# A change to a kernel

A Trainium2 kernel in raw Bass. Each change is traced through the code before it is run; then its result is given, and at the end why.

## The inputs

From the reference program:

~~~python
D_MODEL = 1024
BATCH = 1
SEQ = 256
DEPTH = 2
DN_HEADS = 8
DN_DK = 128
DN_DV = 128
DN_CONV = 4
DN_CHUNK = 64
SB_HEADS = 8
SB_DH = 64
SB_BLOCK = 128
D_FF = 3584
N_EXPERTS = 8
TOP_K = 2
MOE_BLOCK = 128
EPS = 1e-6
N_DENSE = (DEPTH + 1) // 2
N_MOE = DEPTH // 2
N_BRANCH = 2
DN_QK = DN_HEADS * DN_DK
DN_V = DN_HEADS * DN_DV
SB_W = SB_HEADS * SB_DH
_WIDTHS = (2 * DN_QK + DN_V, DN_V, DN_HEADS, DN_HEADS, SB_W, SB_W, SB_W, N_BRANCH * D_MODEL)
IN_COLS = sum(_WIDTHS)
SPLIT_AT = tuple(int(s) for s in np.cumsum(_WIDTHS)[:-1])
DEPTH_2 = 1
N_MEM = 256
SSD_D_INNER = D_MODEL
SSD_HEAD_DIM = 64
SSD_HEADS = SSD_D_INNER // SSD_HEAD_DIM
SSD_GROUPS = 4
SSD_HEADS_PER_GROUP = SSD_HEADS // SSD_GROUPS
SSD_STATE = 128
SSD_CONV = 4
SSD_CHUNK = 128
SSD_CONV_DIM = SSD_D_INNER + 2 * SSD_GROUPS * SSD_STATE
DIL_PAIRS = ((128, 1), (512, 4), (2048, 16))
DIL_HEADS_PER_GROUP = 4
DIL_HEAD_DIM = 64
DIL_HEADS = len(DIL_PAIRS) * DIL_HEADS_PER_GROUP
MEM_HEADS = 4
OFF_Z = 0
def setup_inputs(seed=0):
    out = dict(first_inputs(seed))
    for name, value in second_inputs(seed + 1).items():
        if name != "x":
            out[name + "_2"] = value
    return out
def setup_inputs(seed=0):
    import zlib
    import numpy as np
    out = dict(_drawn_inputs(seed))
    spreads = {}
    factors = {'dn_out_norm': 2.702,
     'router_b': 3.534,
     'dil_q_norm_w_2': 5.625,
     'dil_k_norm_w_2': 4.982,
     'mem_norm_w_2': 5.187,
     'mem_q_norm_w_2': 7.384,
     'mem_k_norm_w_2': 6.007,
     'ssd_conv_b_2': 8.0,
     'ssd_d_2': 8.0,
     'ssd_norm_w_2': 5.355,
     'norm_ffn_w_2': 3.814}
    for name, (base, spread) in spreads.items():
        noise = np.random.default_rng([zlib.crc32(name.encode()), seed]).standard_normal(out[name].shape)
        drawn = base * np.exp(spread * noise) if base else spread * noise
        out[name] = __import__('jax').numpy.asarray(drawn.astype(out[name].dtype))
    for name, factor in factors.items():
        out[name] = (out[name] * factor).astype(out[name].dtype)
    return out
~~~

## The kernel

This version passes the check below. Parts that the changes do not touch are left out, as marked.

~~~python
from contextlib import ExitStack
import numpy as np
import concourse.bass as bass
from concourse import mybir
F32 = mybir.dt.float32
U32 = mybir.dt.uint32
I32 = mybir.dt.int32
F32R = mybir.dt.float32r
ALU = mybir.AluOpType
ACT = mybir.ActivationFunctionType
AX = mybir.AxisListType
P = 128
T = 256
TT = T // P
D = 1024
# ... lines 16 to 18 left out
R = 3
SLOT = 4096
# ... lines 21 to 23 left out
SBH = 8
FF = 3584
NE = 8
# ... lines 27 to 29 left out
Q0, K0, V0, Z0, SQ0, SK0, SV0, GD0, GS0 = 0, 8, 16, 24, 32, 36, 40, 44, 52
# ... lines 31 to 37 left out
ZZ0, XS0, BM0, CM0, DQ0, DK0, DV0, MQ0, G20 = 0, 8, 16, 20, 24, 30, 36, 42, 48
# ... lines 39 to 44 left out
NK = 128
# ... lines 46 to 78 left out
    at, off = {}, 0
    for n, v in cols.items():
        w = np.asarray(v).shape[1]
        at[n] = (off, w)
# ... lines 83 to 99 left out
    def __init__(self, eng, sem):
        self.eng, self.sem, self.n = eng, sem, 0
# ... lines 102 to 107 left out
        self.nc, self.ctx, self.a = nc, ctx, a
# ... lines 109 to 117 left out
        self.ps = ctx.enter_context(nc.psum_tensor("psum_all", [P, 8, 512], F32))
        self.issued = 0
    def sb(self, name, shape, dt=F32, ctx=None):
        return (ctx or self.ctx).enter_context(self.nc.sbuf_tensor(name, shape, dt))
# ... lines 122 to 158 left out
    def stage(self, name):
        return Stage(self, name)
class Stage:
    def __init__(self, k, name):
        self.k, self.name = k, name
    def __enter__(self):
        k = self.k
        self.ctx = ExitStack()
        self.sems = iter(k.banks[k.stage_no % 2])
        self.block = self.ctx.enter_context(k.nc.Block())
# ... lines 169 to 172 left out
    def signals(self, n):
        return [next(self.sems) for _ in range(n)]
    def clear_last(self, pool):
        for s in self.cleared:
            pool.sem_clear(s)
# ... lines 178 to 195 left out
        self.k, self.src, self.h, (self.scale, self.shift) = k, src, h, norm
# ... lines 197 to 201 left out
    def begin(self, signals, out):
        self.squared, self.summed, self.mean, self.root, self.inverse, self.normed, self.ready, self.made, self.split = signals
        self.out = out
# ... lines 205 to 214 left out
    def sums(self, pe):
        for c in range(KC):
            pe.wait_ge(self.squared, c // 2 + 1)
            mm = pe.matmul(self.out, self.k.ones, self.sq[:, c], start=(c == 0), stop=(c == KC - 1))
        mm.then_inc(self.summed, 1)
# ... lines 220 to 227 left out
        h, src, rs = self.h, self.src, self.rs
# ... lines 229 to 240 left out
def project(k, name, src, norm, parts, h, dest, ahead=R, conv=None, extra=None):
    H = 2
# ... lines 243 to 246 left out
        first = k.start[parts[0][0]]
        panels = [(k.start[group] + i, blk0 + 4 * i) for group, n, blk0 in parts for i in range(n)]
        n_all = len(panels)
        c0, cn, taps, bias = conv or (0, 0, None, None)
# ... lines 251 to 264 left out
            def _(pool):
                st.clear_last(pool)
# ... lines 267 to 367 left out
def row_bc(ap, n):
    return ap.unsqueeze(1).to_broadcast([ap.shape[0], n, ap.shape[1]])
def col_bc(ap, n):
    return ap.unsqueeze(2).to_broadcast([ap.shape[0], ap.shape[1], n])
def place_rows(ps, rows, p0=0):
# ... lines 373 to 383 left out
NPT = 5
# ... lines 385 to 387 left out
        rows = k.sb("param_rows", [P, NPT, P], ctx=ctx)
# ... lines 389 to 395 left out
            def _(pool):
                pool.memset(rows[:], 0.0).then_inc(rows_zero, 1)
# ... lines 398 to 458 left out
            def _(dve):
                dve.wait_ge(exp_a, 3)
                for n, i in ((DNH, 0), (DNH, 2), (SSH, 4)):
                    ins = dve.tensor_scalar(k.nega[0:n, i:i + 1], k.nega[0:n, i:i + 1], -1.0, None, ALU.mult)
                ins.then_inc(moved, 1)
class ModulationSums:
    def __init__(self, k, acc, buf, jobs, steps, bank=7):
        self.k, self.acc, self.buf, self.jobs, self.bank = k, acc, buf, jobs, bank
        self.upto = [sum(steps[:i]) for i in range(len(steps) + 1)]
        assert buf is None or self.upto[-1] == 4 * len(jobs)
        self.n_buf = 0 if buf is None else buf.shape[1]
    def begin(self, signals):
        self.made, self.turned, self.added, self.fixed, *self.arrived = signals
# ... lines 472 to 520 left out
FIRST_JOBS = 4
# ... lines 522 to 530 left out
            def _(pool):
                st.clear_last(pool)
            @block.sync
            def _(sp):
                k.issue(sp, g0 + FIRST_JOBS + R)
            @block.tensor
            def _(pe):
                for n in range(FIRST_JOBS):
                    part.column(pe, n)
# ... lines 540 to 548 left out
def rms(k, name, src, out, scale, shift=None, upto=0):
# ... lines 550 to 556 left out
            def _(pool):
                st.clear_last(pool)
            @block.scalar
            def _(act):
                for c in range(0, KC, 2):
                    act.activation(sq[:, c:c + 2], src[:, c:c + 2], ACT.Square).then_inc(squared, 1)
                act.wait_ge(mean, 1)
                act.activation(rs[:], rs[:], ACT.Sqrt).then_inc(root, 1)
            @block.tensor
            def _(pe):
                for c in range(KC):
                    pe.wait_ge(squared, c // 2 + 1)
                    mm = pe.matmul(half(k.ps, 0), k.ones, sq[:, c], start=(c == 0), stop=(c == KC - 1))
                mm.then_inc(summed, 1)
# ... lines 571 to 599 left out
            def _(pool):
                st.clear_last(pool)
# ... lines 602 to 660 left out
def unit_rows(k, name, blk0, n, rows, select, spread, factor, eps, weight=None, pairs=None):
    N = n // 2
    with ExitStack() as ctx:
        sq = k.sb(f"sq_{name}", [P, n, T], ctx=ctx)
        rs = k.sb(f"rs_{name}", [P, T], ctx=ctx)
        with k.stage(name) as st:
            block = st.block
            squared, summed, mean, root, inverse, spreaded, done, paired = st.signals(8)
            x = k.proj[:, blk0:blk0 + n]
            @block.gpsimd
            def _(pool):
                st.clear_last(pool)
                if pairs is not None:
                    pool.tensor_copy(pairs[:], col_bc(k.ident[0:rows, 0:rows], 64)).then_inc(paired, 1)
            @block.scalar
            def _(act):
                for i in range(N):
                    act.activation(sq[:, 2 * i:2 * i + 2], x[:, 2 * i:2 * i + 2], ACT.Square).then_inc(squared, 1)
                act.wait_ge(mean, 1)
                act.activation(rs[0:rows], rs[0:rows], ACT.Sqrt).then_inc(root, 1)
# ... lines 681 to 713 left out
def delta_rule(k, l):
    H = DNH
    SYS = [(c, hh) for c in range(TT) for hh in (0, 4)]
    with ExitStack() as ctx:
# ... lines 718 to 725 left out
        xi = k.h.rearrange("p b (j t) -> p (b j) t", j=2).rearrange("p (g e) t -> p g e t", g=4)
        xt = k.sb(f"invT{l}", [P, 4, 4, P], ctx=ctx)
# ... lines 728 to 732 left out
        with k.stage(f"delta_products{l}") as st:
            block = st.block
            turned, taken, multiplied, spread, decayed, chain, facs, facs_e, in_level, ends = st.signals(10)
            @block.gpsimd
            def _(pool):
                st.clear_last(pool)
            @block.sync
            def _(sp):
                sp.dma_start(level[:], k.a["table_level"].rearrange("p (n t) -> p n t", n=7)).then_inc(in_level, 16)
                sp.wait_ge(in_level, 16)
            @block.tensor
            def _(pe):
# ... lines 745 to 749 left out
                pe.wait_ge(taken, 8)
# ... lines 751 to 758 left out
            def _(dve):
# ... lines 760 to 762 left out
                dve.tensor_tensor(fac[:, 0], fac[:, 0], gcol[:, 0], ALU.subtract).then_inc(facs, 1)
                for g, (c, hh) in enumerate(SYS):
                    for e in range(4):
                        dve.scalar_tensor_tensor(decay[:, g, e], grow[:, hh + e, c * P:(c + 1) * P], gcol[:, c, hh + e:hh + e + 1],
                                                 k.neg_le, ALU.subtract, ALU.add).then_inc(spread, 1)
                dve.wait_ge(facs_e, 2)
                link(dve.tensor_tensor(fac[:, 1], fac[:, 1], bcol[:, 1], ALU.mult))
                for g, (c, hh) in enumerate(SYS):
                    dve.wait_ge(turned, g + 1)
                    dve.tensor_tensor(vb[:, g], k.ps[:, 4 + g, :].rearrange("p (e d) -> p e d", e=4), col_bc(bcol[:, c, hh:hh + 4], P), ALU.mult).then_inc(taken, 1)
                for g, (c, hh) in enumerate(SYS):
                    dve.wait_ge(turned, 4 + g + 1)
                    out = kd[:, g] if c == 0 else kb[:, g - 2]
                    dve.tensor_tensor(out, k.ps[:, g, :].rearrange("p (e d) -> p e d", e=4), col_bc(fac[:, c, hh:hh + 4], P), ALU.mult).then_inc(taken, 1)
# ... lines 777 to 786 left out
            def _(act):
                act.wait_ge(facs, 1)
                for c in range(2):
                    act.activation(fac[:, c], fac[:, c], ACT.Exp).then_inc(facs_e, 1)
                for g in range(4):
                    act.wait_ge(spread, 4 * g + 4)
                    act.activation(decay[:, g], decay[:, g], ACT.Exp).then_inc(decayed, 1)
# ... lines 794 to 871 stand in the diff
            def _(pool):
                st.clear_last(pool)
            @block.tensor
            def _(pe):
# ... lines 876 to 882 left out
                each(0, lambda g, e: xt[:, g, e], lambda g, e: vb[:, g, e]).then_inc(first, 1)
                each(2, lambda g, e: kb[:, g, e], lambda g, e: xt[:, 2 + g, e]).then_inc(first, 1)
                pe.wait_ge(first_out, 1)
                each(4, lambda g, e: kd[:, g, e], lambda g, e: v0[:, 0, g, e]).then_inc(second, 1)
                each(6, lambda g, e: v0[:, 0, g, e], lambda g, e: decay[:, g, e]).then_inc(second, 1)
                pe.wait_ge(first_out, 2)
                pe.wait_ge(second_out, 1)
                each(0, lambda g, e: xt[:, 2 + g, e], lambda g, e: vb[:, 2 + g, e],
                     (lambda g, e: nw[:, g, e], lambda g, e: s1[:, g, e])).then_inc(third, 1)
                pe.wait_ge(third_out, 1)
                each(2, lambda g, e: v0[:, 1, g, e], lambda g, e: decay[:, 2 + g, e],
                     (lambda g, e: s1[:, g, e], lambda g, e: k.proj[:, Q0 + 4 * g + e, P:T])).then_inc(fourth, 1)
            o4 = k.o[:, 0:8].rearrange("p (g e) t -> p g e t", g=2)
            @block.scalar
            def _(act):
                act.wait_ge(first, 1)
                act.activation(v0[:, 0], banks(0), ACT.Copy).then_inc(first_out, 1)
                act.wait_ge(first, 2)
                act.activation(nw, banks(2), ACT.Copy, scale=-1.0).then_inc(first_out, 1)
                act.wait_ge(second, 1)
                act.activation(s1, banks(4), ACT.Copy).then_inc(second_out, 1)
                act.wait_ge(third, 1)
                act.activation(v0[:, 1], banks(0), ACT.Copy).then_inc(third_out, 1)
                act.wait_ge(second, 2)
# ... lines 907 to 909 left out
    with ExitStack() as ctx:
        sq = k.sb(f"sq_out{l}", [P, 8, T], ctx=ctx)
        rs = k.sb(f"rs_out{l}", [P, T], ctx=ctx)
        with k.stage(f"delta_norm{l}") as st:
            block = st.block
            squared, summed, mean, root, inverse, spreaded, weighed, done = st.signals(8)
# ... lines 916 to 919 left out
            def _(pool):
                st.clear_last(pool)
# ... lines 922 to 929 left out
            def _(pe):
# ... lines 931 to 933 left out
                mm.then_inc(summed, 1)
# ... lines 935 to 940 left out
            def _(dve):
                dve.wait_ge(summed, 1)
                dve.tensor_scalar(rs[0:8], k.ps[0:8, 0, 0:T], 1.0 / P, EPS, ALU.mult, ALU.add).then_inc(mean, 1)
# ... lines 944 to 950 left out
def to_tokens(k, name, blk0, n, out):
    with k.stage(name) as st:
        turned, moved = st.signals(2)
        block = st.block
        @block.gpsimd
        def _(pool):
            st.clear_last(pool)
        @block.tensor
        def _(pe):
            for b in range(n):
                for i in range(TT):
                    mm = pe.transpose(place_rows(k.ps, P)[:, b, i * P:(i + 1) * P], k.proj[:, blk0 + b, i * P:(i + 1) * P], k.ident)
                mm.then_inc(turned, 1)
        @block.scalar
        def _(act):
# ... lines 966 to 1069 stand in the diff
    with ExitStack() as ctx:
        merged = k.sb(f"merged_{name}", [P, KC, T], ctx=ctx)
        tmp = k.sb(f"tmp_{name}", [P, KC, T], ctx=ctx)
        with k.stage(name) as st:
            block = st.block
            opened, made, taken, chain, out_made, out_taken = st.signals(6)
            @block.gpsimd
            def _(pool):
                st.clear_last(pool)
            @block.sync
            def _(sp):
                k.issue(sp, first + n_all + ahead)
            def gate_of(i):
                return k.proj[:, gates[i]:gates[i] + 8]
            @block.scalar
            def _(act):
                for i in range(len(parts)):
                    act.activation(gate_of(i), gate_of(i), ACT.Sigmoid).then_inc(opened, 1)
            def place(i, j):
# ... lines 1089 to 1095 stand in the diff
                    if wide:
                        total = sum(p[1] for p in panels)
                        if total > 4 or len(panels) > 1:
                            for g, kb in panels:
                                pe.wait_ge(k.loaded[g % R], k.value[g])
                        else:
                            pe.wait_ge(k.loaded[panels[0][0] % R], k.value[panels[0][0]])
                        for j in range(KC):
                            kdone = 0
# ... lines 1105 to 1111 stand in the diff
                    else:
                        for m, (g, _) in enumerate(panels):
                            pe.wait_ge(k.loaded[g % R], k.value[g])
# ... lines 1115 to 1121 stand in the diff
                for m in range(2):
                    g = wout + m
                    pe.wait_ge(k.loaded[g % R], k.value[g])
                    w = k.ring[:, g % R].rearrange("p (c n) -> p c n", c=KC)
                    for j in range(4):
                        for c in range(KC):
                            mm = pe.matmul(place(len(parts), 4 * m + j), w[:, c, j * P:(j + 1) * P], merged[:, c],
# ... lines 1129 to 1131 left out
            def _(dve):
                link = Chain(dve, chain)
                n_used = first
                for i, (panels, _) in enumerate(parts):
# ... lines 1136 to 1139 left out
                    if i == 0:
                        dve.tensor_tensor(merged[:], ps, gate_of(i), ALU.mult).then_inc(taken, 1)
                    else:
                        dve.wait_ge(taken, i)
                        link(dve.tensor_tensor(tmp[:], ps, gate_of(i), ALU.mult))
                        dve.tensor_tensor(merged[:], merged[:], tmp[:], ALU.add).then_inc(taken, 1)
# ... lines 1146 to 1152 left out
class DenseSwiglu:
    def __init__(self, k, tiles, signals, up_used, down_used, hidden_free, weight):
        self.k, self.weight = k, weight
# ... lines 1156 to 1159 left out
    def bound(self, pe, first):
        for b in range(4):
            mm = pe.matmul(self.k.ps[:, 4 + b, :], self.zero[:, 0:P], self.zero[:], start=first, stop=not first,
                           skip_group_check=True)
        return mm
    def products(self, pe, it):
# ... lines 1166 to 1179 left out
        for j in range(4):
            pe.wait_ge(self.hidden, it * 4 + (j + 2))
            for d in range(KC):
                mm = pe.matmul(self.acc[d], w2[:, j, d * P:(d + 1) * P], self.hid[:, j], start=False, stop=False,
                               skip_group_check=True)
# ... lines 1185 to 1213 left out
def ffn(k, norm, gate):
    F = FF // 512
    HALF = SLOT // 2
    with ExitStack() as ctx:
# ... lines 1218 to 1224 left out
        extra = ModulationSums(k, k.sb("modulation_sums_next", [P, FIRST_JOBS, 512], ctx=ctx), k.sb("modulation_rows", [P, 4, 2, 512], ctx=ctx),
# ... lines 1226 to 1238 left out
            def _(pool):
                st.clear_last(pool)
                pool.memset(zero[:], 0.0).then_inc(zeroed, 1)
# ... lines 1242 to 1384 left out
        tiles = (k.sb("moe_silu", [P, 4, T], ctx=ctx), k.sb("moe_hidden", [P, 4, T], ctx=ctx), k.sb("moe_zero", [P, 512], ctx=ctx))
# ... lines 1386 to 1616 left out
            def _(pool):
                st.clear_last(pool)
            @block.sync
            def _(sp):
                for q in range(2):
                    for h in range(2):
                        load_expert_up(k, sp, q, h, 0, 0)
                for h in range(2):
                    load_expert_down(k, sp, h, 0)
# ... lines 1626 to 1675 left out
            def _(pool):
                st.clear_last(pool)
# ... lines 1678 to 1731 left out
        mt = k.sb("memT", [P, KC, T], ctx=ctx)
# ... lines 1733 to 1738 left out
                def _(pool):
                    st.clear_last(pool)
                @block.sync
                def _(sp):
                    sp.dma_start(rows[:], k.a["mem_2"][0].rearrange("(i p) d -> p i d", p=P)).then_inc(in_mem, 16)
# ... lines 1744 to 1751 left out
                def _(act):
                    act.wait_ge(turned, 1)
                    act.activation(mt[:], place_rows(k.ps, P)[:, 0:KC], ACT.Copy).then_inc(moved, 1)
        k.proj = k.sb("mem_proj", [P, 12, T], ctx=ctx)
# ... lines 1756 to 1760 left out
            def _(pool):
                st.clear_last(pool)
            @st.block.scalar
            def _(act):
                act.activation(mk[:], k.proj[:, 0:6], ACT.Copy).then_inc(moved, 1)
# ... lines 1766 to 1770 left out
        def _(pool):
            st.clear_last(pool)
        @st.block.sync
        def _(sp):
            sp.dma_start(dst, k.a[name]).then_inc(in_table, 16)
            sp.wait_ge(in_table, 16)
# ... lines 1777 to 1793 left out
            def _(pool):
                st.clear_last(pool)
                pool.tensor_copy(pairs[:], col_bc(k.ident[0:MH, 0:MH], 64)).then_inc(paired, 1)
# ... lines 1797 to 1824 left out
    W = T + P
# ... lines 1826 to 1836 left out
            def _(pool):
                st.clear_last(pool)
# ... lines 1839 to 1856 left out
            def _(act):
                act.wait_ge(multiplied, 1)
                act.activation(cb[:], k.ps[:, 4:8, 0:W], ACT.Copy).then_inc(moved, 1)
# ... lines 1860 to 1865 left out
            def _(pool):
                st.clear_last(pool)
# ... lines 1868 to 1900 left out
                def take(b):
                    dve.wait_ge(out_ready, 2 * b + 2)
                    dve.scalar_tensor_tensor(k.o[:, b], k.proj[:, XS0 + b], k.col("ssd_d", b, 1), k.ps[:, 4 + b % 2, 0:T],
                                             ALU.mult, ALU.add).then_inc(out_taken, 1)
# ... lines 1905 to 1912 left out
            def _(act):
                for h in range(H):
                    act.wait_ge(placed, 3 * h + 3)
                    act.activation(dec[:, h % 4], dec[:, h % 4], ACT.Exp).then_inc(exped, 1)
# ... lines 1917 to 1926 left out
            def _(pool):
                st.clear_last(pool)
# ... lines 1929 to 1971 left out
        turn = k.sb("turns", [P, T], ctx=ctx)
# ... lines 1973 to 1979 left out
            def _(pool):
                st.clear_last(pool)
            @block.sync
            def _(sp):
                sp.dma_start(posi[:], k.a["positions_2"]).then_inc(in_pos, 16)
# ... lines 1985 to 2015 left out
            def _(act):
                act.wait_ge(angled, 1)
                act.activation(sn[:], sn[:], ACT.Sin).then_inc(sined, 1)
                act.activation(cs[:], cs[:], ACT.Sin).then_inc(sined, 1)
# ... lines 2020 to 2031 left out
            def _(pool):
                st.clear_last(pool)
            @block.tensor
            def _(pe):
                def first(n):
                    if n >= 2:
                        pe.wait_ge(maxed, n - 1)
                    score(pe, n, flat(2 * (n % 2))).then_inc(scored, 1)
# ... lines 2040 to 2109 left out
        vt = k.sb("dil_v", [P, TT, 6 * P], ctx=ctx)
# ... lines 2111 to 2159 left out
PEER_RAW, PEER_HIGH, QUAD = 6, 3, 4
# ... lines 2161 to 2170 left out
        self.ident, self.ones, self.iota = (k.sb(f"peer_{n}", [P, P], F32R, ctx=ctx) for n in ("ident", "ones", "iota"))
        def units(name, first, n, dt, shape=None):
# ... lines 2173 to 2178 left out
        self.first = units("peer_first", PEER_RAW, 2, F32, [P, 4, QUAD, NK])
        self.second = units("peer_second", PEER_RAW + 2, 2, F32, [P, 4, QUAD, NK])
# ... lines 2181 to 2183 left out
        self.rows = k.nc.alloc_sbuf_tensor_at("out_rows", [P, TT, D], F32, offset=k.h_at)
        self.at = grid_at + 64 * 1024
# ... lines 2186 to 2188 left out
        self.at = grid_at + 104 * 1024
# ... lines 2190 to 2201 left out
    def place(self, name, shape, dt=F32):
        t = self.k.nc.alloc_sbuf_tensor_at(name, shape, dt, offset=self.at)
        self.at += 4 * int(np.prod(shape[1:]))
        return t
    def load(self, sp, n):
        src = self.k.a["peer_down"][n] if n < NK else self.k.a["peer_up"][n - NK]
# ... lines 2208 to 2211 left out
    H = PH
    qt, kn, kt, sc = m.qt, m.kn, m.kt, m.sc
    with k.stage("peer_scores") as st:
        block = st.block
        in_keys, turned, moved, scored, scores_out, h_made, h_split = st.signals(7)
        @block.gpsimd
        def _(pool):
            st.clear_last(pool)
        @block.sync
        def _(sp):
            sp.dma_start(kn[:], k.a["peer_sub_keys_2"][0].rearrange("h c k d -> k (h c) d")).then_inc(in_keys, 16)
            for n in range(PEER_RAW):
                m.load(sp, n)
# ... lines 2225 to 2246 left out
        def _(dve):
            dve.wait_ge(h_made, 1)
            dve.tensor_tensor(m.h_low[:], k.h, m.h_high[:].bitcast(F32), ALU.subtract).then_inc(h_split, 1)
            for dst, src in ((m.ident, k.ident), (m.ones, k.ones), (m.iota, k.iota)):
                dve.tensor_copy(dst[:], src).then_inc(h_split, 1)
def peer_values(k, m):
    H = PH
# ... lines 2254 to 2257 left out
        block = st.block
        high_made, low_made, summed, gelued, chain, ranked, apart, exped, normed, chosen, turned, moved = st.signals(12)
        @block.gpsimd
        def _(pool):
            st.clear_last(pool)
        @block.sync
        def _(sp):
            for n in range(PEER_RAW, NK + PEER_RAW):
                sp.wait_ge(summed, n - PEER_RAW + 1)
                m.load(sp, n)
# ... lines 2268 to 2352 left out
            def take(n):
                side, i = divmod(n, TT)
                keys = ixf[:, i].rearrange("p (h c) r -> p h c r", c=2)[:, :, side, :].unsqueeze(2).to_broadcast([P, H, TOPK, TOPK])
                link(dve.tensor_tensor(hot[:], hot[:], keys, ALU.mult))
# ... lines 2357 to 2382 left out
    N = T // QUAD
    i1, g = m.lists[:, 0], m.lists[:, 1]
    with k.stage("peer_grid") as st:
        block = st.block
        apart, squared, made_first, made_second, multiplied, weighed = st.signals(6)
        @block.gpsimd
        def _(pool):
            st.clear_last(pool)
# ... lines 2391 to 2443 left out
def peer_mix(k, m, out):
    with ExitStack() as ctx:
        zrow = k.sb("zero_row", [1, P], ctx=ctx)
        with k.stage("peer_mix") as st:
            block = st.block
            zeroed, coef_high, coef_low, high_made, low_made, summed, out_done, moved, stored = st.signals(9)
# ... lines 2450 to 2452 left out
            def _(pool):
                st.clear_last(pool)
                pool.memset(zrow[:], 0.0).then_inc(zeroed, 1)
# ... lines 2456 to 2465 left out
            def bound(pe, first):
                for b in range(4):
                    mm = pe.matmul(k.ps[:, 4 + b, :], zrow[:], k.ones[0:1, 0:1].to_broadcast([1, 512]), start=first, stop=not first,
                                   skip_group_check=True)
# ... lines 2470 to 2513 left out
            def _(dve):
                for n in range(NK):
# ... lines 2516 to 2521 left out
                    dve.tensor_tensor(m.low[:, (NK + n) % PEER_RAW], m.raw[:, (NK + n) % PEER_RAW], m.high[:, (NK + n) % PEER_HIGH].bitcast(F32),
                                      ALU.subtract).then_inc(low_made, 1)
def setup(k):
# ... lines 2525 to 2527 left out
    k.ring = k.sb("weight_ring", [P, R, SLOT])
# ... lines 2529 to 2534 left out
    k.mod = k.sb("mod", [P, L, 48])
# ... lines 2536 to 2542 left out
    at = constants()[1]
# ... lines 2544 to 2547 left out
    k.ident, k.ones, k.tri_ge = table("ident"), table("ones"), table("tri_ge")
    k.neg_le, k.msk_lt, k.neg_lt = table("neg_le"), table("msk_lt"), table("neg_lt")
    k.iota, k.perm, k.inv = table("iota"), table("perm"), table("inv")
    k.pick, k.pick64, k.qk_scale, k.qk_eps = table("pick"), table("pick64"), table("qk_scale"), table("qk_eps")
    def col(name, i, n):
        tile, r0 = k.col_at[name]
# ... lines 2554 to 2580 left out
def program(nc, a, out):
    with ExitStack() as ctx:
# ... lines 2583 to 2585 left out
        for l in range(L):
            with ExitStack() as lc:
                if l == 0:
                    first_modulation(k)
                k.o = k.sb(f"branch_out{l}", [P, 16, T], ctx=lc)[:]
                k.proj = k.sb(f"projected{l}", [P, NBLK1, T], ctx=lc)[:]
                with ExitStack() as pc:
                    extra = ModulationSums(k, k.sb(f"modulation_sums{l}", [P, 2, 512], ctx=pc),
# ... lines 2594 to 2605 stand in the diff
            else:
                rms(k, f"norm_ffn{l}", k.xT, k.h, k.mod[:, l, 32:40], k.mod[:, l, 24:32])
                with ExitStack() as lc:
                    weight = k.sb("expert_weight", [P, NE, T], ctx=lc)
                    gathered = k.sb("expert_tokens", [P, NE, D], ctx=lc)
                    scatter = k.sb("expert_scatter", [P, NE, T], ctx=lc)
                    largest = k.sb("expert_largest", [1, 1], I32, ctx=lc)
                    router(k, weight, gathered, scatter, largest)
# ... lines 2614 to 2617 left out
def second_mixer(k):
    with ExitStack() as ctx:
# ... lines 2620 to 2622 left out
        k.proj = k.sb("projected2", [P, NBLK2, T], ctx=ctx)[:]
        project(k, "projections2", k.xT, (k.col("norm_mix_2", 0, 8), None), [("in2_a", 6, 0), ("in2_b", 12, 24)], k.h, k.proj,
                conv=(2, 4, "conv_2", "conv_b_2"))
        k.o = k.sb("branch_out2", [P, 16, T], ctx=ctx)[:]
        ssd(k)
# ... lines 2628 to 2635 stand in the diff
        peer_scores(k, m)
        peer_values(k, m)
        peer_grid(k, m)
        peer_mix(k, m, out)
_INS = ["x", "c", "ada_w", "ada_b", "norm_mix", "norm_ffn", "w_in", "conv_w", "dn_a_log", "dn_dt_bias", "dn_out_norm",
# ... lines 2641 to 2649 left out
    main, _, level, dil = constants()
# ... lines 2651 to 2654 left out
    given.update(table_main=main, table_level=level, table_dil=dil)
# ... lines 2656 to 2663 left out
~~~

## The check

Each version is built for the chip and then run in the instruction-level simulator with its race detector on. The run must end, and the outputs must be finite and agree with the reference within bounds. A version can fail by a data race, a semaphore race, a deadlock, NaN or inf, wrong values, a read of memory that it has not written, or a refusal by the build. The simulator fills memory that was never written with NaN and refuses most reads of bytes that still belong to an earlier tile.

## Change 1, to the kernel above

~~~diff
--- before.py
+++ after.py
@@ -794,78 +794,100 @@
                 act.activation(grow[:, :, P:T], grow[:, :, P:T], ACT.Exp).then_inc(ends, 1)
         mt = k.proj[:, V0:V0 + 8].rearrange("p b (j t) -> p (b j) t", j=2).rearrange("p (g e) t -> p g e t", g=4)
         px = k.proj[:, K0:K0 + 8].rearrange("p b (j t) -> p (b j) t", j=2).rearrange("p (g e) t -> p g e t", g=4)
+        sb = StickBreaking(k)
         with k.stage(f"delta_inverse{l}") as st:
             block = st.block
-            started, masked, right, copied, both, updated = st.signals(6)
+            masked, right, copied, both, updated = st.signals(5)
+            sb.begin(st.signals(14))
+            N = 28
+            LAST = N - 4
             def bank(b):
                 return k.ps[:, b, :].rearrange("p (e t) -> p e t", e=4)
+            def updates(n):
+                return 2 * n + 2 if n < LAST else 2 * LAST + n - LAST + 1
             @block.gpsimd
             def _(pool):
                 st.clear_last(pool)
             @block.vector
             def _(dve):
-                for g in range(4):
-                    for x in (xi, xt):
-                        dve.tensor_copy(x[:, g], row_bc(k.ident, 4)).then_inc(started, 1)
                 def mask(n):
                     if n >= 4:
                         dve.wait_ge(right, n - 4 + 1)
+                        dve.wait_ge(updated, updates(n - 4))
                     dve.tensor_tensor(mt[:, n % 4], lower[:, n % 4], row_bc(level[:, n // 4], 4), ALU.mult).then_inc(masked, 1)
                 for n in range(4):
                     mask(n)
-                dve.wait_ge(started, 8)
-                for n in range(28):
+                ident = row_bc(k.ident, 4)
+                for n in range(N):
                     g = n % 4
-                    dve.wait_ge(both, n + 1)
-                    if n >= 4:
-                        dve.wait_ge(updated, 2 * n - 8 + 2)
                     b = 2 + 2 * (g % 2)
-                    dve.tensor_tensor(xi[:, g], xi[:, g], bank(b), ALU.subtract).then_inc(updated, 1)
-                    dve.tensor_tensor(xt[:, g], xt[:, g], bank(b + 1), ALU.subtract).then_inc(updated, 1)
-                    if n + 4 < 28:
+                    if n < 4:
+                        dve.wait_ge(right, n + 1)
+                        dve.tensor_tensor(xi[:, g], ident, bank(g % 2), ALU.subtract).then_inc(updated, 1)
+                        dve.wait_ge(masked, n + 1)
+                        dve.tensor_tensor(xt[:, g], ident, mt[:, g], ALU.subtract).then_inc(updated, 1)
+                    else:
+                        dve.wait_ge(both, n - 4 + 1)
+                        dve.wait_ge(updated, updates(n - 4))
+                        if n < LAST:
+                            dve.tensor_tensor(xi[:, g], xi[:, g], bank(b), ALU.subtract).then_inc(updated, 1)
+                        dve.tensor_tensor(xt[:, g], xt[:, g], bank(b + 1), ALU.subtract).then_inc(updated, 1)
+                    if n + 4 < N:
                         mask(n + 4)
+                    sb.vector(dve, n)
             @block.tensor
             def _(pe):
-                pe.wait_ge(started, 8)
                 def right_product(n):
                     g = n % 4
                     pe.wait_ge(masked, n + 1)
                     if n >= 4:
-                        pe.wait_ge(updated, 2 * (n - 4) + 2)
-                    if n >= 2:
-                        pe.wait_ge(copied, n - 1)
+                        pe.wait_ge(updated, updates(n - 4))
+                    if n >= 6:
+                        pe.wait_ge(copied, n - 6 + 1)
+                    elif n >= 2:
+                        pe.wait_ge(updated, updates(n - 2))
                     for e in range(4):
-                        mm = pe.matmul(bank(g % 2)[:, e], mt[:, g, e], xi[:, g, e], start=True, stop=True)
+                        mm = pe.matmul(bank(g % 2)[:, e], mt[:, g, e], xi[:, g, e] if n >= 4 else k.ident, start=True, stop=True)
                     mm.then_inc(right, 1)
                 def both_products(n):
                     g = n % 4
-                    pe.wait_ge(copied, n + 1)
-                    if n >= 2:
-                        pe.wait_ge(updated, 2 * (n - 2) + 2)
+                    pe.wait_ge(copied, n - 4 + 1)
+                    if n >= 6:
+                        pe.wait_ge(updated, updates(n - 2))
                     b = 2 + 2 * (g % 2)
-                    for e in range(4):
-                        pe.matmul(bank(b)[:, e], xt[:, g, e], px[:, g, e], start=True, stop=True)
+                    if n < LAST:
+                        for e in range(4):
+                            pe.matmul(bank(b)[:, e], xt[:, g, e], px[:, g, e], start=True, stop=True)
                     for e in range(4):
                         mm = pe.matmul(bank(b + 1)[:, e], px[:, g, e], xt[:, g, e], start=True, stop=True)
                     mm.then_inc(both, 1)
-                for n in range(28 + 1):
-                    if n < 28:
+                sb.turn(pe)
+                for n in range(N + 1):
+                    if n < N:
                         right_product(n)
-                    if n >= 1:
+                    if n >= 5:
                         both_products(n - 1)
+                    sb.tensor(pe, n)
             @block.scalar
             def _(act):
-                for n in range(28):
-                    act.wait_ge(right, n + 1)
+                sb.values(act)
+                for n in range(N):
                     if n >= 4:
-                        act.wait_ge(both, n - 4 + 1)
-                    act.activation(px[:, n % 4], bank(n % 2), ACT.Copy).then_inc(copied, 1)
+                        act.wait_ge(right, n + 1)
+                        if n >= 8:
+                            act.wait_ge(both, n - 8 + 1)
+                        act.activation(px[:, n % 4], bank(n % 2), ACT.Copy).then_inc(copied, 1)
+                    sb.scalar(act, n)
+                sb.scalar(act, N)
         v0 = brow[:].rearrange("p h (j t) -> p (h j) t", j=2).rearrange("p (c g e) t -> p c g e t", c=2, g=2)
         s1 = xi[:, 0:2]
         nw = xi[:, 2:4]
         with k.stage(f"delta_outputs{l}") as st:
             block = st.block
             first, first_out, second, second_out, third, third_out, fourth = st.signals(7)
+            @block.sync
+            def _(sp):
+                k.issue(sp, k.start[f"up_dn{l}"] + R)
             def banks(b):
                 return k.ps[:, b:b + 2, :].rearrange("p g (e t) -> p g e t", e=4)
             @block.gpsimd
@@ -966,104 +988,104 @@
             act.wait_ge(turned, n)
             for i in range(TT):
                 act.activation(out[:, i].rearrange("p (b d) -> p b d", b=n), place_rows(k.ps, P)[:, 0:n, i * P:(i + 1) * P], ACT.Copy).then_inc(moved, 1)
-def stick_breaking(k, l):
+class StickBreaking:
     W = T + P
-    with ExitStack() as ctx:
-        vt = k.sb(f"sb_v{l}", [P, TT, 4 * P], ctx=ctx)
-        to_tokens(k, f"sb_turn{l}", SV0, 4, vt)
-        z = k.sb(f"sb_z{l}", [P, 4, W], ctx=ctx)
-        e = k.sb(f"sb_e{l}", [P, 4, W], ctx=ctx)
-        at = k.sb(f"sb_att{l}", [P, 2, W], ctx=ctx)
-        with k.stage(f"sb_heads{l}") as st:
-            block = st.block
-            scored, z_ready, act_chain, logged, dve_chain, summed_in, summed, shifted, attn, out_ready, out_taken = st.signals(11)
-            H = SBH
-            def diag(t):
-                return t.rearrange("p (i t) -> p i t", i=3)[:, 0:3:2, :]
-            @block.gpsimd
-            def _(pool):
-                st.clear_last(pool)
-            @block.tensor
-            def _(pe):
-                def score(h):
-                    if h >= 2:
-                        pe.wait_ge(z_ready, h - 1)
-                    rows, b = slice(64 * (h % 2), 64 * (h % 2) + 64), h // 2
-                    pe.matmul(k.ps[:, h % 2, 0:T], k.proj[rows, SK0 + b, 0:P], k.proj[rows, SQ0 + b, :], start=True, stop=True)
-                    pe.matmul(k.ps[:, h % 2, T:W], k.proj[rows, SK0 + b, P:T], k.proj[rows, SQ0 + b, P:T], start=True, stop=True).then_inc(scored, 1)
-                def later(h):
-                    pe.wait_ge(summed_in, h + 1)
-                    if h >= 2:
-                        pe.wait_ge(shifted, h - 1)
-                    o = k.ps[:, 2 + h % 2, :]
-                    s = e[:, h % 4]
-                    pe.matmul(o[:, 0:T], k.tri_ge, s[:, 0:T], start=True, stop=False, skip_group_check=True)
-                    pe.matmul(o[:, P:T], k.ones, s[:, T:W], start=False, stop=True, skip_group_check=True)
-                    pe.matmul(o[:, T:W], k.tri_ge, s[:, T:W], start=True, stop=True, skip_group_check=True).then_inc(summed, 1)
-                def mix(h):
-                    pe.wait_ge(attn, h + 1)
-                    if h >= 4 and h % 2 == 0:
-                        pe.wait_ge(out_taken, h // 2 - 1)
-                    r0 = 64 * (h % 2)
-                    o = k.ps[r0:r0 + 64, 4 + (h // 2) % 2, :]
-                    pe.matmul(o[:, 0:T], vt[:, 0, 64 * h:64 * h + 64], at[:, h % 2, 0:T], start=True, stop=False, skip_group_check=True)
-                    pe.matmul(o[:, P:T], vt[:, 1, 64 * h:64 * h + 64], at[:, h % 2, T:W], start=False, stop=True, skip_group_check=True).then_inc(out_ready, 1)
-                for i in range(H + 3):
-                    if i < H:
-                        score(i)
-                    if 0 <= i - 2 < H:
-                        later(i - 2)
-                    if 0 <= i - 3 < H:
-                        mix(i - 3)
-            @block.vector
-            def _(dve):
-                link = Chain(dve, dve_chain)
-                def first(h):
-                    dve.wait_ge(scored, h + 1)
-                    dve.tensor_scalar(z[:, h % 4], k.ps[:, h % 2, 0:W], 64 ** -0.5, None, ALU.mult).then_inc(z_ready, 1)
-                def second(h):
-                    dve.wait_ge(logged, h + 1)
-                    s = e[:, h % 4]
-                    link(dve.scalar_tensor_tensor(s, z[:, h % 4], 0.0, s, ALU.max, ALU.add))
-                    dve.tensor_tensor(diag(s), diag(s), row_bc(k.msk_lt, 2), ALU.mult).then_inc(summed_in, 1)
-                def third(h):
-                    dve.wait_ge(summed, h + 1)
-                    zz = z[:, h % 4]
-                    link(dve.tensor_tensor(zz, zz, k.ps[:, 2 + h % 2, 0:W], ALU.subtract))
-                    dve.tensor_tensor(diag(zz), diag(zz), row_bc(k.neg_lt, 2), ALU.add).then_inc(shifted, 1)
-                for i in range(H + 2):
-                    if i < H:
-                        first(i)
-                    if 0 <= i - 1 < H:
-                        second(i - 1)
-                    if 0 <= i - 2 < H:
-                        third(i - 2)
-            @block.scalar
-            def _(act):
-                link = Chain(act, act_chain)
-                def soft(h):
-                    act.wait_ge(z_ready, h + 1)
-                    if h >= 4:
-                        act.wait_ge(summed, h - 3)
-                    s = e[:, h % 4]
-                    link(act.activation(s, z[:, h % 4], ACT.Abs))
-                    link(act.activation(s, s, ACT.Exp, scale=-1.0))
-                    act.activation(s, s, ACT.Ln, bias=1.0).then_inc(logged, 1)
-                def weight(h):
-                    act.wait_ge(shifted, h + 1)
-                    if h >= 2:
-                        act.wait_ge(out_ready, h - 1)
-                    act.activation(at[:, h % 2], z[:, h % 4], ACT.Exp).then_inc(attn, 1)
-                def take(b):
-                    act.wait_ge(out_ready, 2 * b + 2)
-                    act.activation(k.o[:, 8 + b], k.ps[:, 4 + b % 2, 0:T], ACT.Copy).then_inc(out_taken, 1)
-                for i in range(H + 4):
-                    if i < H:
-                        soft(i)
-                    if 0 <= i - 2 < H:
-                        weight(i - 2)
-                    if i >= 4 and (i - 4) % 2 == 1:
-                        take((i - 4) // 2)
+    H = SBH
+    def __init__(self, k):
+        self.k = k
+        def tiles(s):
+            return k.ring[:, s, 0:self.H * self.W].rearrange("p (h w) -> p h w", h=self.H)
+        self.z, self.e, self.at = tiles(0), tiles(1), tiles(2)
+        self.vt = k.ring[:, 0, self.H * self.W:SLOT].rearrange("p (i w) -> p i w", i=TT)
+    def begin(self, signals):
+        (self.turned, self.valued, self.scored, self.z_ready, self.grown, self.logged, self.joined, self.summed_in, self.summed,
+         self.lowered, self.shifted, self.attn, self.mixed, self.taken) = signals
+    def bank(self, i):
+        return self.k.ps[:, 6 + i, :]
+    def turn(self, pe):
+        for i in range(TT):
+            for b in range(4):
+                mm = pe.transpose(self.bank(i)[:, b * P:(b + 1) * P], self.k.proj[:, SV0 + b, i * P:(i + 1) * P], self.k.ident)
+            mm.then_inc(self.turned, 1)
+    def values(self, act):
+        for i in range(TT):
+            act.wait_ge(self.turned, i + 1)
+            act.activation(self.vt[:, i], self.bank(i), ACT.Copy).then_inc(self.valued, 1)
+    def scores(self, pe, h):
+        k, W = self.k, self.W
+        if h < 2:
+            pe.wait_ge(self.valued, h + 1)
+        else:
+            pe.wait_ge(self.z_ready, h - 1)
+        rows, b = slice(64 * (h % 2), 64 * (h % 2) + 64), h // 2
+        o = self.bank(h % 2)
+        pe.matmul(o[:, 0:T], k.proj[rows, SK0 + b, 0:P], k.proj[rows, SQ0 + b, :], start=True, stop=True)
+        pe.matmul(o[:, T:W], k.proj[rows, SK0 + b, P:T], k.proj[rows, SQ0 + b, P:T], start=True, stop=True).then_inc(self.scored, 1)
+    def sums(self, pe, h):
+        k, W = self.k, self.W
+        pe.wait_ge(self.summed_in, h + 1)
+        if h >= 1:
+            pe.wait_ge(self.shifted, h)
+        o, s = self.bank(0), self.e[:, h]
+        pe.matmul(o[:, 0:T], k.tri_ge, s[:, 0:T], start=True, stop=False, skip_group_check=True)
+        pe.matmul(o[:, P:T], k.ones, s[:, T:W], start=False, stop=True, skip_group_check=True)
+        pe.matmul(o[:, T:W], k.tri_ge, s[:, T:W], start=True, stop=True, skip_group_check=True).then_inc(self.summed, 1)
+    def mix(self, pe, h):
+        j, W = h // 2, self.W
+        pe.wait_ge(self.attn, h + 1)
+        if j >= 1 and h % 2 == 0:
+            pe.wait_ge(self.taken, j)
+        r0 = 64 * (h % 2)
+        o = self.bank(1)[r0:r0 + 64, 0:T]
+        pe.matmul(o, self.vt[:, 0, 64 * h:64 * h + 64], self.at[:, h, 0:T], start=True, stop=False, skip_group_check=True)
+        pe.matmul(o[:, P:T], self.vt[:, 1, 64 * h:64 * h + 64], self.at[:, h, T:W], start=False, stop=True, skip_group_check=True).then_inc(self.mixed, 1)
+    def tensor(self, pe, n):
+        if n < self.H:
+            self.scores(pe, n)
+        if n >= 10 and n % 2 == 0 and (n - 10) // 2 < self.H:
+            self.sums(pe, (n - 10) // 2)
+        if n >= 13 and n % 2 == 1 and (n - 13) // 2 < self.H:
+            self.mix(pe, (n - 13) // 2)
+    def vector(self, dve, n):
+        k = self.k
+        def diag(t):
+            return t.rearrange("p (i t) -> p i t", i=3)[:, 0:3:2, :]
+        h = n - 8
+        if 0 <= h < self.H:
+            dve.wait_ge(self.logged, h + 1)
+            s = self.e[:, h]
+            dve.scalar_tensor_tensor(s, self.z[:, h], 0.0, s, ALU.max, ALU.add).then_inc(self.joined, 1)
+            dve.wait_ge(self.joined, h + 1)
+            dve.tensor_tensor(diag(s), diag(s), row_bc(k.msk_lt, 2), ALU.mult).then_inc(self.summed_in, 1)
+        h = (n - 9) // 2
+        if n % 2 == 1 and 0 <= h < self.H:
+            dve.wait_ge(self.summed, h + 1)
+            z = self.z[:, h]
+            dve.tensor_tensor(z, z, self.bank(0)[:, 0:self.W], ALU.subtract).then_inc(self.lowered, 1)
+            dve.wait_ge(self.lowered, h + 1)
+            dve.tensor_tensor(diag(z), diag(z), row_bc(k.neg_lt, 2), ALU.add).then_inc(self.shifted, 1)
+    def scalar(self, act, n):
+        k = self.k
+        h = n
+        if h < self.H:
+            s = self.e[:, h]
+            act.wait_ge(self.scored, h + 1)
+            act.activation(self.z[:, h], self.bank(h % 2)[:, 0:self.W], ACT.Copy, scale=64 ** -0.5).then_inc(self.z_ready, 1)
+            act.wait_ge(self.z_ready, h + 1)
+            act.activation(s, self.z[:, h], ACT.Abs).then_inc(self.grown, 1)
+            act.wait_ge(self.grown, 2 * h + 1)
+            act.activation(s, s, ACT.Exp, scale=-1.0).then_inc(self.grown, 1)
+        for h in range(3 * (n - 8), min(3 * (n - 8) + 3, self.H)) if n >= 8 else ():
+            act.wait_ge(self.grown, 2 * h + 2)
+            act.activation(self.e[:, h], self.e[:, h], ACT.Ln, bias=1.0).then_inc(self.logged, 1)
+        h = (n - 12) // 2
+        if n % 2 == 0 and 0 <= h < self.H:
+            act.wait_ge(self.shifted, h + 1)
+            act.activation(self.at[:, h], self.z[:, h], ACT.Exp).then_inc(self.attn, 1)
+        j = (n - 16) // 4
+        if n >= 16 and n % 4 == 0 and j < 4:
+            act.wait_ge(self.mixed, 2 * j + 2)
+            act.activation(k.proj[:, SQ0 + j], self.bank(1)[:, 0:T], ACT.Copy).then_inc(self.taken, 1)
 def branches(k, name, parts, gates, wout, gate, ahead=R):
     n_all = sum(len(p) for p, _ in parts) + 2
     first = parts[0][0][0][0]
@@ -1089,7 +1111,7 @@
                 return half(k.ps, 8 * (i % 2) + j)
             @block.tensor
             def _(pe):
-                for i, (panels, src0) in enumerate(parts):
+                for i, (panels, src) in enumerate(parts):
                     if i >= 2:
                         pe.wait_ge(taken, i - 1)
                     wide = panels[0][1]
@@ -1105,7 +1127,7 @@
                             for g, kb in panels:
                                 w = k.ring[:, g % R, 0:kb * D].rearrange("p (c n) -> p c n", c=kb)
                                 for c in range(kb):
-                                    mm = pe.matmul(place(i, j), w[:, c, j * P:(j + 1) * P], k.o[:, src0 + kdone],
+                                    mm = pe.matmul(place(i, j), w[:, c, j * P:(j + 1) * P], src[:, kdone],
                                                    start=(kdone == 0), stop=(kdone == total - 1))
                                     kdone += 1
                         mm.then_inc(k.used, len(panels))
@@ -1115,7 +1137,7 @@
                             w = k.ring[:, g % R].rearrange("p (c n) -> p c n", c=KC)
                             for j in range(4):
                                 for c in range(KC):
-                                    mm = pe.matmul(place(i, 4 * m + j), w[:, c, j * P:(j + 1) * P], k.o[:, src0 + c],
+                                    mm = pe.matmul(place(i, 4 * m + j), w[:, c, j * P:(j + 1) * P], src[:, c],
                                                    start=(c == 0), stop=(c == KC - 1))
                             mm.then_inc(k.used, 1)
                 pe.wait_ge(taken, len(parts))
@@ -2594,12 +2616,11 @@
                                            k.o.rearrange("p (u e) t -> p u (e t)", u=4).rearrange("p u (e n) -> p u e n", e=2),
                                            [(l, j) for j in range(FIRST_JOBS, 12)], [3, 2, 0, 0, 0, 0, 0, 0, 4, 4, 4, 4, 4, 4, 3])
                     project(k, f"projections{l}", k.xT, (k.mod[:, l, 8:16], k.mod[:, l, 0:8]), [(f"in_a{l}", 8, 0), (f"in_b{l}", 7, 32)],
-                            k.h, k.proj, conv=(0, 6, f"conv{l}", None), extra=extra)
+                            k.h, k.proj, ahead=0, conv=(0, 6, f"conv{l}", None), extra=extra)
                 delta_rule(k, l)
-                stick_breaking(k, l)
                 s = k.start
-                branches(k, f"branches{l}", [([(s[f"up_dn{l}"], None), (s[f"up_dn{l}"] + 1, None)], 0),
-                                             ([(s[f"up_sb{l}"], 4)], 8)], (GD0, GS0), s[f"out{l}"], k.mod[:, l, 16:24],
+                branches(k, f"branches{l}", [([(s[f"up_dn{l}"], None), (s[f"up_dn{l}"] + 1, None)], k.o[:, 0:8]),
+                                             ([(s[f"up_sb{l}"], 4)], k.proj[:, SQ0:SQ0 + 4])], (GD0, GS0), s[f"out{l}"], k.mod[:, l, 16:24],
                          0)
             if l == 0:
                 ffn(k, (k.mod[:, l, 32:40], k.mod[:, l, 24:32]), k.mod[:, l, 40:48])
@@ -2628,8 +2649,8 @@
         dilated(k)
         memory_attention(k, mk, mv)
         s = k.start
-        branches(k, "branches2", [([(s["br_ssd"], None), (s["br_ssd"] + 1, None)], 0), ([(s["br_dil"], 2)], 8),
-                                  ([(s["br_mem"], 3), (s["br_mem"] + 1, 3)], 10)], (G20, G20 + 8, G20 + 16), s["out2"], None)
+        branches(k, "branches2", [([(s["br_ssd"], None), (s["br_ssd"] + 1, None)], k.o[:, 0:8]), ([(s["br_dil"], 2)], k.o[:, 8:10]),
+                                  ([(s["br_mem"], 3), (s["br_mem"] + 1, 3)], k.o[:, 10:16])], (G20, G20 + 8, G20 + 16), s["out2"], None)
 def peer(k, out):
     with ExitStack() as ctx:
         m = PeerMemory(k, ctx)
~~~

### Trace

1. The hunks in order.
 - `delta_inverse`: drops `started`; takes 5 + 14 signals; level 0 is built from `k.ident`; `copied`/`both` now count from n = 4; the last level skips `xi`; `sb.*` calls are interleaved. PSUM banks 0-5 serve the inverse, 6-7 serve `sb`.
 - `delta_outputs`: new SP block, `k.issue(sp, k.start[f"up_dn{l}"] + R)`.
 - `stick_breaking` becomes class `StickBreaking`: tiles in `k.ring` slots 0-2, result into `k.proj[:, SQ0+j]`.
 - `branches`: an AP `src` replaces offset `src0`.
 - `program`: `ahead=0` in `project`; call sites pass APs.

2. Level 0 algebra. Formerly xi = xt = I, so right = mtᵀ, px = mtᵀ, and the updates were xi - mtᵀ and xt - mt. Now the matmul of `mt` with `k.ident` gives mtᵀ, `xi = ident - bank(g % 2)`, and `xt = ident - mt`. The values are the same. VectorE takes one PSUM input in the first and none in the second. `row_bc(k.ident, 4)` is [128,4,128], matching both partners.

3. Counts of `updated`. n = 0 gives 2 and n = 23 gives 48. n = 24..27 add one each: 49..52. `updates(24)` = 48 + 0 + 1 = 49, and `updates(27)` = 52. They agree. Does a skipped `xi` update leave a reader short? The right products for n = 24..27 read `xi` from n-4 = 20..23, which are updated. Afterwards `s1` and `nw` overwrite `xi`, and of the inverse the printed output products use only `xt`.

4. Banks 0 and 1. Right product n = 2..5 waits `updates(n - 2)`, whose VectorE read of that bank is complete. For n = 6 the wait is `copied` ≥ 1, and the first copy is n = 4. For n = 27 it is `copied` ≥ 22; copy 25 is number 22. The bank's last reader is covered every time.

5. Banks 2-5. `both_products(4)` waits `copied` ≥ 1 and finds banks 2,3 fresh; n = 5 finds 4,5 fresh. n = 6 waits `updates(4)` = 10, and n = 27 waits `updates(25)` = 50. VectorE waits `both` ≥ n-3, the number of `both_products(n)`. `px` rewritten by copy 8 waits `both` ≥ 1, which is n = 4's reader. `mask(n)` waits both PE (`right` ≥ n-3) and VectorE's own read (`updated`). No overlap remains.

6. Ring tiles. H·W = 8·384 = 3072 elements, and `vt` is 3072..4096 = 2·512, so it fits slot 0. Could a weight DMA still be landing there? `ahead=0` limits the request in `project` to its own panels, which are consumed in it. The next printed issue is in `delta_outputs`, after the inverse's block. It asks for R = 3 panels: `up_dn`, `up_dn+1`, `up_sb`. The body of `issue` and the panel list are left out; the requested end `first + n_all` is consistent with `up_dn` following. The modulation jobs in `project` have their own buffer, viewed over `k.o`. Later DMA writes against the ring's readers are separated by the stage boundary.

7. Are 19 signals available? The constructor of the banks is left out. The layer's `project` takes 9 for the norm and four plus `arrived` for the modulation, besides its own; the modulation buffer has 4 units. That suggests 17 plus its own, so 19 shows no visible shortage.

8. Values and scores. Transposes fill banks 6 and 7; ACT copies after `turned` 1 and 2. `scores(0)` waits `valued` 1 and `scores(1)` waits 2; `scores(2)` waits `z_ready` 1 and `scores(7)` waits 6. Each is the bank's previous reader. PE's `valued` ≥ 2 also covers `vt` for `mix`. The two score matmuls cover columns 0..383, all that ACT reads.

9. ACT chain. Copy raises `z_ready` to h+1, awaited; Abs raises `grown` to 2h+1, awaited; Exp makes 2h+2. Ln runs at n = 8 (h 0-2), 9 (3-5), 10 (6,7), waiting `grown`, which is already 16 at the end. VectorE reads h = 0 at n = 8 and h = 7 at n = 15 after `logged`. The Trainium skill's vector page says the drain does not protect a same-engine read-after-write; here `joined` and `lowered` are awaited between dependent VectorE operations.

10. Do scores in bank 6 collide with `sums(0)`? `sums(0)` waits `summed_in` 1, which follows `logged` 1; ACT had awaited `z_ready` 8 before that Ln. Later sums wait `shifted` ≥ h, after VectorE's awaited PSUM read. Bank 7: `mix(0)` waits `attn` 1, later than all score reads; `mix(2)` waits `taken` 1. Heads 2j and 2j+1 occupy partitions 0-63 and 64-127, different quadrants, so the clear of the second group does not touch the first, as the Trainium skill's PSUM page gives the zero region.

11. Does VectorE at n = 9 wait for a PE operation that itself needs VectorE n = 10? It waits `summed` 1 from PE iteration 10. Before that PE needs `masked` 11 (mask 10, issued at VectorE n = 6), `updates(6)`, `copied` 5, then `both_products(9)` with `copied` 6 and `updates(7)`. All precede the stall. Copy 9 on ACT needs `right` 10 and `both` 2, also available.

12. A middle trip: VectorE n = 15 waits `summed` 4 from PE 16. PE 16 needs `masked` 17 (VectorE 12), `updates(12)`, `copied` 12 from copy 15, and `updates(13)`. ACT before copy 15 has done Exp h = 1 at n = 14, needing `shifted` 2 from VectorE 11. PE 15 does `mix(1)`, needing `attn` 2 from ACT 14. No cycle. The last: VectorE 23 waits PE 24 in the same pattern, with h = 7. ACT 26 waits `shifted` 8; PE 27 mixes head 7; `sb.scalar(act, N)` takes j = 3 on `mixed` 8. All four takes are issued: n = 16, 20, 24, 28.

13. Take writes blocks 32-35. Their readers are the scores, complete through `z_ready` awaited on ACT. V0 and K0 scratch lies in 8-23, and SK0 and SV0 are 36-43. The branch gates are 44-59, so the `Sigmoid` leaves 32-35 alone.

14. `branches`: `src[:, kdone]` runs 0..3 over SQ0..SQ0+3; delta has 0..7. For `branches2`, the slices 0:8, 8:10 and 10:16 match offsets 0, 8, 10 with totals 8, 2, 6.

15. Forecast: no fault follows from the printed lines. The riskiest new access is the scratch in `k.ring`; `ahead=0` with the issue moved to `delta_outputs` closes it. The next riskiest is the n = 9 stall, closed by masks running four trips ahead. The residual risk is the unseen body of `issue` and the bank size.

Verdict before the run: it passes the check (chance of passing: 85 in 100).

### Result

The version passed the check. It also gave the right result on a Trainium2 chip.

## Why change 1 passed

A near version failed with a data race:

~~~text
PsumBankConflict: PSUM bank conflict (core 0): PE WRITE(psum_all) and the earlier Activation READ(psum_all) both use PSUM bank 7, partitions 0-31, and nothing orders them: the earlier instruction is Activation instruction #190 and engine PE is only synchronized with Activation instructions through #189.
Prior Instruction I-4034 : ACT Activation wait:S[stage0_signal17]>=2 out=[dt.float32@projected0_set+8192:[[15360, 128], [1, 256]]] in=[dt.float32@psum_all_set+3584:[[4096, 128], [1, 256]], 0, 1, 0] func=ActivationFunctionType.Copy  update:S[stage0_signal18]++1
[cut]
~~~

From that version to this one:

~~~diff
--- before.py
+++ after.py
@@ -1034,8 +1034,8 @@
         j, W = h // 2, self.W
         pe.wait_ge(self.attn, h + 1)
-        if j >= 2 and h % 2 == 0:
-            pe.wait_ge(self.taken, j - 1)
+        if j >= 1 and h % 2 == 0:
+            pe.wait_ge(self.taken, j)
         r0 = 64 * (h % 2)
-        o = self.k.ps[r0:r0 + 64, 7, T * (j % 2):T * (j % 2) + T]
+        o = self.bank(1)[r0:r0 + 64, 0:T]
         pe.matmul(o, self.vt[:, 0, 64 * h:64 * h + 64], self.at[:, h, 0:T], start=True, stop=False, skip_group_check=True)
         pe.matmul(o[:, P:T], self.vt[:, 1, 64 * h:64 * h + 64], self.at[:, h, T:W], start=False, stop=True, skip_group_check=True).then_inc(self.mixed, 1)
@@ -1086,5 +1086,5 @@
         if n >= 16 and n % 4 == 0 and j < 4:
             act.wait_ge(self.mixed, 2 * j + 2)
-            act.activation(k.proj[:, SQ0 + j], k.ps[:, 7, T * (j % 2):T * (j % 2) + T], ACT.Copy).then_inc(self.taken, 1)
+            act.activation(k.proj[:, SQ0 + j], self.bank(1)[:, 0:T], ACT.Copy).then_inc(self.taken, 1)
 def branches(k, name, parts, gates, wout, gate, ahead=R):
     n_all = sum(len(p) for p, _ in parts) + 2
~~~

The place that could most easily have broken is PSUM bank 7, where `mix` writes and ACT copies each finished pair into `k.proj`. ACT at n = 16 issues the `attn` Exp for head 2, then the copy for j = 0. `mix(2)` waits `attn` 3, which covers the Exp but not the copy behind it. `pe.wait_ge(self.taken, j)` with j = 1 covers the copy.

The near version alternated between the two 256-column halves of bank 7 and waited only from j = 2, with `taken` ≥ j - 1. Its message fits the j = 0 copy: it waits for value 2, input offset 3584 = 7·512, output offset 8192 = 32·256, block SQ0. PE was synchronized only through Activation #189, likely that Exp; the copy is #190. The PE write is not named and is likely `mix(2)`, heads on partitions 0-63.

The deciding rule is in the Trainium skill's PSUM page and in the message: two engines may not use one bank and quadrant at once, even in disjoint columns. The added wait closes no cycle: the copy needs `mixed` 2, raised by `mix(1)` at PE n = 15, before `mix(2)` at 17. The near version was not run on the chip as far as shown; by that page its overlap could do harm there.

The trace in hindsight. The outcome was forecast rightly. Step 10 decided it: "`mix(2)` waits `taken` 1" is the exact line the near version lacked, though step 15 named the ring as riskiest. The recounts agree: `updates(25)` = 50, `copied` ≥ 22 at n = 27, takes at n = 16, 20, 24, 28.

Step 12 did not follow the `taken` wait for a cycle; there is none, as ACT 16 needs only `right` 17, `both` 9, `shifted` 3 and `mixed` 2. Step 6 rested on the left-out body of `issue` and on the panel order, and step 7 guessed the number of signals. The simulator pass settles both for this build, and the separate chip run gave the right result.

To carry over. When two engines alternate between halves of one PSUM bank, check that the writer waits for the other engine's last access anywhere in that bank and quadrant, not only in its own columns. A wait on an earlier instruction of that engine does not cover the read issued after it.
